# Hand-over from the first dense phase to the second mixer: pool layout of the residual tiles and pacing of the deferred normalisation steps

A Trainium2 kernel in Tile, reviewed for correctness before it was run.

## The reference

~~~python
import math
import jax, jax.numpy as jnp
from jax import lax
import numpy as np
D_MODEL = 1024
BATCH = 1
SEQ = 1024
DEPTH = 2
GRID_W = 64
NUM_MIXERS = 2
HEAD_DIM = 64
MIX_WIDTH = D_MODEL
A_HEADS = MIX_WIDTH // HEAD_DIM
A_WIN_ROWS = 8
A_WIN_COLS = 16
B_Q_HEADS = MIX_WIDTH // HEAD_DIM
B_KV_HEADS = 4
B_QBLK = 128
ROPE_THETA = 10000.0
ROPE_SECTION = HEAD_DIM // 2
PLE_DIM = 256
NORM_EPS = 1e-6
kernel_name = "hybrid_natten_gqa_axial_rope_encoder"
def rms_norm(x, g):
    xf = x.astype(jnp.float32)
    y = xf * lax.rsqrt(jnp.mean(xf * xf, axis=-1, keepdims=True) + NORM_EPS)
    return (y * g.astype(jnp.float32)).astype(x.dtype)
def _na_indices(rows):
    win_r = min(A_WIN_ROWS, rows)
    win_c = A_WIN_COLS
    r = np.arange(rows)
    c = np.arange(GRID_W)
    rs = np.clip(r - win_r // 2, 0, rows - win_r)
    cs = np.clip(c - win_c // 2, 0, GRID_W - win_c)
    key_r = rs[:, None] + np.arange(win_r)[None, :]
    key_c = cs[:, None] + np.arange(win_c)[None, :]
    idx = key_r[:, None, :, None] * GRID_W + key_c[None, :, None, :]
    idx = idx.reshape(rows, GRID_W, win_r * win_c).astype(np.int32)
    dr = (key_r - r[:, None] + (A_WIN_ROWS - 1)).astype(np.int32)
    dc = (key_c - c[:, None] + (A_WIN_COLS - 1)).astype(np.int32)
    return idx, dr, dc
def mixer_a(h, w_in, rpb, w_out):
    b, s, _ = h.shape
    rows = s // GRID_W
    idx_np, dr, dc = _na_indices(rows)
    nk = idx_np.shape[-1]
    proj = h @ w_in
    q, k, v, gate = jnp.split(proj, 4, axis=-1)
    to_heads = lambda t: t.reshape(b, s, A_HEADS, HEAD_DIM).transpose(0, 2, 1, 3)
    q, k, v = to_heads(q), to_heads(k), to_heads(v)
    bias = rpb[:, dr[:, None, :, None], dc[None, :, None, :]]
    bias = bias.reshape(A_HEADS, rows, GRID_W, nk).transpose(1, 0, 2, 3)
    q_blk = q.reshape(b, A_HEADS, rows, GRID_W, HEAD_DIM).transpose(2, 0, 1, 3, 4)
    idx = jnp.asarray(idx_np)
    scale = 1.0 / math.sqrt(HEAD_DIM)
    def row_block(args):
        qb, ib, bb = args
        flat = ib.reshape(-1)
        kg = jnp.take(k, flat, axis=2).reshape(b, A_HEADS, GRID_W, nk, HEAD_DIM)
        vg = jnp.take(v, flat, axis=2).reshape(b, A_HEADS, GRID_W, nk, HEAD_DIM)
        sc = jnp.einsum('bhqd,bhqnd->bhqn', qb, kg).astype(jnp.float32) * scale
        sc = sc + bb.astype(jnp.float32)[None]
        pr = jax.nn.softmax(sc, axis=-1).astype(vg.dtype)
        return jnp.einsum('bhqn,bhqnd->bhqd', pr, vg)
    o = lax.map(row_block, (q_blk, idx, bias))
    o = o.transpose(1, 0, 3, 2, 4).reshape(b, s, MIX_WIDTH)
    return (o * jax.nn.silu(gate)) @ w_out
def _axial_rope(seq):
    t = jnp.arange(seq)
    row = (t // GRID_W).astype(jnp.float32)
    col = (t % GRID_W).astype(jnp.float32)
    n_freq = ROPE_SECTION // 2
    inv = jnp.power(ROPE_THETA, -jnp.arange(n_freq, dtype=jnp.float32) * 2.0 / ROPE_SECTION)
    ang_r = row[:, None] * inv[None, :]
    ang_c = col[:, None] * inv[None, :]
    return jnp.cos(ang_r), jnp.sin(ang_r), jnp.cos(ang_c), jnp.sin(ang_c)
def _rotate(x, cos, sin):
    x1, x2 = jnp.split(x, 2, axis=-1)
    return jnp.concatenate([x1 * cos - x2 * sin, x2 * cos + x1 * sin], axis=-1)
def _apply_axial_rope(x, tabs):
    cos_r, sin_r, cos_c, sin_c = tabs
    xf = x.astype(jnp.float32)
    xr = _rotate(xf[..., :ROPE_SECTION], cos_r, sin_r)
    xc = _rotate(xf[..., ROPE_SECTION:], cos_c, sin_c)
    return jnp.concatenate([xr, xc], axis=-1).astype(x.dtype)
def mixer_b(h, w_in, q_norm_g, k_norm_g, w_out):
    b, s, _ = h.shape
    group = B_Q_HEADS // B_KV_HEADS
    kv_w = B_KV_HEADS * HEAD_DIM
    proj = h @ w_in
    q, k, v, gate = jnp.split(proj, [MIX_WIDTH, MIX_WIDTH + kv_w, MIX_WIDTH + 2 * kv_w], axis=-1)
    q = rms_norm(q.reshape(b, s, B_Q_HEADS, HEAD_DIM), q_norm_g).transpose(0, 2, 1, 3)
    k = rms_norm(k.reshape(b, s, B_KV_HEADS, HEAD_DIM), k_norm_g).transpose(0, 2, 1, 3)
    v = v.reshape(b, s, B_KV_HEADS, HEAD_DIM).transpose(0, 2, 1, 3)
    tabs = _axial_rope(s)
    q = _apply_axial_rope(q, tabs)
    k = _apply_axial_rope(k, tabs)
    nb = s // B_QBLK
    q_blk = q.reshape(b, B_KV_HEADS, group, nb, B_QBLK, HEAD_DIM).transpose(3, 0, 1, 2, 4, 5)
    scale = 1.0 / math.sqrt(HEAD_DIM)
    def q_block(qb):
        sc = jnp.einsum('bkgqd,bksd->bkgqs', qb, k).astype(jnp.float32) * scale
        pr = jax.nn.softmax(sc, axis=-1).astype(v.dtype)
        return jnp.einsum('bkgqs,bksd->bkgqd', pr, v)
    o = lax.map(q_block, q_blk)
    o = o.transpose(1, 0, 4, 2, 3, 5).reshape(b, s, MIX_WIDTH)
    return (o * jax.nn.silu(gate)) @ w_out
def setup_inputs(seed: int = 0) -> dict:
    key = jax.random.key(seed)
    ks = jax.random.split(key, 16)
    n_a = (DEPTH + NUM_MIXERS - 1) // NUM_MIXERS
    n_b = DEPTH // NUM_MIXERS
    kv_w = B_KV_HEADS * HEAD_DIM
    b_in_w = 2 * MIX_WIDTH + 2 * kv_w
    nrm = lambda k, shape, fan: jax.random.normal(k, shape, jnp.float32) * (fan ** -0.5)
    gain = lambda k, shape: 1.0 + 0.05 * jax.random.normal(k, shape, jnp.float32)
    return {
        "x": jax.random.normal(ks[0], (BATCH, SEQ, D_MODEL), jnp.float32),
        "p": jax.random.normal(ks[1], (DEPTH, BATCH, SEQ, PLE_DIM), jnp.float32),
        "norm_g": gain(ks[2], (DEPTH, D_MODEL)),
        "a_w_in": nrm(ks[3], (n_a, D_MODEL, 4 * MIX_WIDTH), D_MODEL),
        "a_rpb": 0.1 * jax.random.normal(ks[4], (n_a, A_HEADS, 2 * A_WIN_ROWS - 1, 2 * A_WIN_COLS - 1), jnp.float32),
        "a_w_out": nrm(ks[5], (n_a, MIX_WIDTH, D_MODEL), MIX_WIDTH),
        "b_w_in": nrm(ks[6], (n_b, D_MODEL, b_in_w), D_MODEL),
        "b_q_norm": gain(ks[7], (n_b, HEAD_DIM)),
        "b_k_norm": gain(ks[8], (n_b, HEAD_DIM)),
        "b_w_out": nrm(ks[9], (n_b, MIX_WIDTH, D_MODEL), MIX_WIDTH),
        "ple_norm_g": gain(ks[10], (DEPTH, D_MODEL)),
        "ple_w_gate": nrm(ks[11], (DEPTH, D_MODEL, D_MODEL), D_MODEL),
        "ple_w_proj": nrm(ks[12], (DEPTH, PLE_DIM, D_MODEL), PLE_DIM),
        "final_norm_g": gain(ks[13], (D_MODEL,)),
    }
def reference(x, p, norm_g, a_w_in, a_rpb, a_w_out, b_w_in, b_q_norm, b_k_norm,
              b_w_out, ple_norm_g, ple_w_gate, ple_w_proj, final_norm_g):
    for i in range(DEPTH):
        h = rms_norm(x, norm_g[i])
        j = i // NUM_MIXERS
        if i % NUM_MIXERS == 0:
            y = mixer_a(h, a_w_in[j], a_rpb[j], a_w_out[j])
        else:
            y = mixer_b(h, b_w_in[j], b_q_norm[j], b_k_norm[j], b_w_out[j])
        x = x + y
        g = jax.nn.sigmoid(rms_norm(x, ple_norm_g[i]) @ ple_w_gate[i])
        x = x + g * (p[i] @ ple_w_proj[i])
    return rms_norm(x, final_norm_g)
_drawn_inputs = setup_inputs
def setup_inputs(seed=0):
    import zlib
    import numpy as np
    out = dict(_drawn_inputs(seed))
    spreads = {}
    factors = {'norm_g': 7.064, 'a_rpb': 8.0, 'b_q_norm': 8.0, 'b_k_norm': 8.0, 'ple_norm_g': 122.44}
    for name, (base, spread) in spreads.items():
        noise = np.random.default_rng([zlib.crc32(name.encode()), seed]).standard_normal(out[name].shape)
        drawn = base * np.exp(spread * noise) if base else spread * noise
        out[name] = __import__('jax').numpy.asarray(drawn.astype(out[name].dtype))
    for name, factor in factors.items():
        out[name] = (out[name] * factor).astype(out[name].dtype)
    return out
~~~

## The kernel before

This version deadlocked:

~~~text
DeadlockException: Deadlock detected!
Tile d_7053 (needed by I-7054, InstMatmult from kernel.py::270) is waiting for a slot of tag 'd' (without tag= or offset=, a tile's tag is its name) of pool 'bpd' (bufs=1); all of that tag's slots are held by d_6941.
If the tiles on a line above must be live at the same time, raise bufs= for their tag or give some of them another tag.
  line 1217, in kernel: with tile.TileContext(nc) as tc:
~~~

Parts that the change does not touch are left out, as marked.

~~~python
import math
from contextlib import ExitStack
import numpy as np
import concourse.bass as bass
import concourse.tile as tile
from concourse import mybir
from concourse._compat import with_exitstack
from concourse.masks import make_identity
F32 = mybir.dt.float32
F32R = mybir.dt.float32r
BF16 = mybir.dt.bfloat16
I32 = mybir.dt.int32
AF = mybir.ActivationFunctionType
ALU = mybir.AluOpType
AX = mybir.AxisListType
PSUM = bass.MemoryType.PSUM
DRAM = bass.MemoryType.DRAM
NT = 8
KC = 8
D = 1024
HD = 64
NH = 16
EPS = 1e-6
BIG = 1e30
WSLOTS = 4
CA = (1.0, 0.5, 1.25, 1.0, 0.75)
CB = (1.25, 1.0, 2.0, 0.5, 1.0)
CN = (1.5, 0.0, 1.0, 1.0, 1.5)
DG, DR, DQ, DY, NP = 1, 2, 2, 1, 8
KT, KN = 2, 4
DO = (2, 3)
DD = ((3, 2), (3, 2))
DT = (5, 2)
FIN = (4, 4)
HOLD = 2
DP = 1
KD, KS = 3, 4
QD = (2, 5, 8)
QS_AT = 5
QO = (4, 6)
AGE, LAG = 3, 3
YS = (11, 11)
YLOAD_A, YLOAD_B = 1, 118
OPEN3 = 5
TAGS_A = [("th", 512, 2), ("tb", 640, 2), ("th", 512, 2), ("G", 512, 3)]
TAGS_B = [("th", 512, 2)]
# ... lines 47 to 63 left out
UNIT = {n: i for i, n in enumerate(weight_units())}
# ... lines 65 to 68 left out
def lay_out(inp):
    g = {k: np.asarray(v) for k, v in inp.items()}
    W = np.empty((len(UNIT), 128, 1024), np.float32)
# ... lines 72 to 131 left out
def trunk(ctx, tc, x, xT, wts, bias, gains, hgains, mask, rope, out):
    nc = tc.nc
    sync, act, dve, pool, pe = nc.sync, nc.scalar, nc.vector, nc.gpsimd, nc.tensor
    glob = ctx.enter_context(tc.tile_pool(name="glob", bufs=1))
    wp1 = ctx.enter_context(tc.tile_pool(name="wp1", bufs=WSLOTS))
    stg = ctx.enter_context(tc.tile_pool(name="stg", bufs=2))
    dram = ctx.enter_context(tc.tile_pool(name="dram", bufs=1, space=DRAM))
    ctx.enter_context(tc.manual_schedule())
    ident = glob.tile([128, 128], F32, name="ident")
    make_identity(nc, ident)
    neghalf = glob.tile([128, 32], F32, name="neghalf")
    pool.memset(neghalf, -0.5)
    HTh = glob.tile([128, NT, KC, 128], F32R, name="HTh")
    HTl = glob.tile([128, NT, KC, 128], F32R, name="HTl")
    GN = glob.tile([128, 5, 8], F32, name="GN")
    rt = glob.tile([128, 8], F32, name="rt")
    R = glob.tile([128, 1024], F32, name="R")
    xD = dram.tile([8, 128, 1024], F32, name="xD")
    yD = [[dram.tile([NT, 128, 8, 128], F32, name=f"yD{l}{c}") for c in "hl"] for l in range(2)]
    ppD = [dram.tile([8, 128, 1024], F32, name=f"ppD{l}") for l in range(2)]
    def bcast(ap, offset, n, parts=128):
        return bass.AP(tensor=ap.tensor, offset=ap.offset + offset, ap=[[0, parts], [1, n]])
    class Weights:
        def __init__(self):
# ... lines 156 to 161 left out
            self.alloc = {1: lambda: [wp1.tile([128, 1024], F32R, name=f"w{c}1") for c in "hl"]}
# ... lines 163 to 168 left out
        def stage(self, force=False, most=2):
            if not force and self.clock - self.last < self.lag:
                return
            while self.staged < len(self.q) and self.staged < self.split + most:
                key, pid = self.q[self.staged]
                s = stg.tile([128, 1024], F32, name="wstage")
# ... lines 175 to 221 left out
    WQ = Weights()
# ... lines 223 to 353 left out
    def head_end(sb, h, hf, rs, Ops, ylive, layer, gg, talloc):
        pair = h // 2
        b = (h % 2) * 64
        if h % 2 == 0:
            Y = sb.tile([128, 512], F32, name="Y", bufs=2)
            rb = sb.tile([128, 512], F32, name="rb", bufs=2)
            r8 = sb.tile([128, 8], F32, name="r8", bufs=4)
# ... lines 361 to 365 left out
        def rows():
            r8T = sb.tile([128, 32], F32, name="r8T", bufs=2)
            dve.transpose(r8T.rearrange("p (a c) -> p a c", a=4), r8[:, None].to_broadcast([128, 4, 8]))
            rD = dram.tile([8, 128], F32, name="rD", bufs=4)
# ... lines 370 to 404 left out
        G = gg.pop((pair, hf))
# ... lines 406 to 429 left out
    def gate_items(key, pair, hf, alloc, sb, gg):
        def evac(ps):
            th = sb.tile([128, 512], F32, name="th", bufs=2)
            G = sb.tile([128, 512], F32, name="G", bufs=3)
# ... lines 434 to 440 left out
    def pp_items(l, alloc, sb, tags):
        items = []
        for hf in range(2):
            for cc, th in [(cc, th) for cc in range(4) for th in range(2)]:
                def f(hf=hf, cc=cc, th=th):
# ... lines 446 to 453 left out
                    o = sb.tile([128, width], F32, name=tag, bufs=n)[:, :512]
# ... lines 455 to 462 left out
    def mixer_a():
        with ExitStack() as es:
            one = es.enter_context(tc.tile_pool(name="aone", bufs=1))
            pd = es.enter_context(tc.tile_pool(name="apd", bufs=2, space=PSUM))
            psS = es.enter_context(tc.tile_pool(name="aps", bufs=2, space=PSUM))
            psT = es.enter_context(tc.tile_pool(name="apt", bufs=2, space=PSUM))
            psO = es.enter_context(tc.tile_pool(name="apo", bufs=2, space=PSUM))
            sb = es.enter_context(tc.tile_pool(name="asb", bufs=2))
            V = one.tile([128, NT, 4, 128], F32R, name="V")
            MK = one.tile([128, 5, 128], F32, name="MK")
            def dalloc():
                return pd.tile([128, 512], F32, name="d")
            def valloc():
                return pd.tile([128, 512], F32, name="d")[:, :256]
            gg, ylive = {}, {}
            QS, KA, KB, TB, RS, SP, OP = {}, {}, {}, {}, {}, {}, {}
            later = Later()
            US = [None]
# ... lines 481 to 497 left out
            def qk_evac(h, hf):
                def evac(ps):
                    if hf == 0:
                        QS[h] = qkp.tile([128, 1024], F32R, name="QS")
                        KA[h] = qkp.tile([128, 1024], F32R, name="KA")
                        KB[h] = qkp.tile([128, 1024], F32R, name="KB")
# ... lines 504 to 506 left out
                    raw = sb.tile([128, 512], F32, name="th", bufs=2)
                    dve.tensor_tensor(raw, ps, R[:, s], ALU.mult)
                    def one():
                        act.activation(qs[lo, s], raw[lo], AF.Copy, scale=-0.125)
                        act.activation(ka[hi, s], raw[hi], AF.Copy)
# ... lines 512 to 515 left out
                    def three():
                        pool.tensor_copy(kb[lo, s], kb[hi, s])
                    for i, f in enumerate((one, two, three)):
                        if h == 0:
                            f()
# ... lines 521 to 528 left out
            def bias_in(h):
                u = sb.tile([128, 16, 24], F32, name="u", bufs=1)
                sync.dma_start(u, bias[h].rearrange("p (r c) -> p r c", r=16))
                return u
            def table(h, u):
                tb = sb.tile([128, 640], F32, name="tb").rearrange("p (k c) -> p k c", k=5)
# ... lines 535 to 541 left out
            def f_S(h, j):
                k0, k1 = near(j)
                n = (k1 - k0 + 1) * 128
                ps = psS.tile([128, 512], F32, name="s")
# ... lines 546 to 549 left out
                if j == 0:
                    RS[h] = sb.tile([128, 8], F32, name="rs", bufs=3)
# ... lines 552 to 556 left out
                sp = sb.tile([128, 384], F32, name="sp", bufs=3)
                mn = sb.tile([128, 1], F32, name="mn", bufs=3)
# ... lines 559 to 567 left out
            def f_T(h, j):
# ... lines 569 to 571 left out
                ps = psT.tile([128, 4, 128], F32, name="t")
# ... lines 573 to 578 left out
            def talloc():
                return psT.tile([128, 4, 128], F32, name="t")
            def f_AV(h, kb):
# ... lines 582 to 584 left out
                for hf in range(2):
# ... lines 586 to 589 left out
                    if first:
                        OP[h][hf] = psO.tile([128, 512], F32, name="o")
# ... lines 592 to 597 left out
                    if last:
                        fin = head_end(sb, h, hf, RS[h][:, 4 * hf:4 * hf + 4], OP[h][hf], ylive, 0, gg, talloc)
                        if fin:
                            later.add(FIN[0], fin)
            e2 = es.enter_context(ExitStack())
            ini = e2.enter_context(tc.tile_pool(name="ini", bufs=1))
            stat = one.tile([128, 8], F32, name="stat")
            XT = [[ini.tile([128, 2, 512], F32, name=f"XT{hf}{i}") for i in range(4)] for hf in range(2)]
            xin = e2.enter_context(tc.tile_pool(name="xin", bufs=4))
            X = {}
            def load_t(hf, i):
                sync.dma_start(XT[hf][i], xT[2 * i:2 * i + 2, :, hf * 512:hf * 512 + 512].rearrange("k p t -> p k t"))
            def load(t):
                X[t] = xin.tile([128, D], F32, name="X")
                sync.dma_start(X[t], x[t])
            def square(t):
                junk = ini.tile([128, D], BF16, name="junk")
# ... lines 615 to 669 left out
            banks = [psS.tile([128, 512], F32, name="s") for _ in range(2)]
# ... lines 671 to 680 left out
            qkp = es.enter_context(tc.tile_pool(name="qkp", bufs=2))
            ptp = es.enter_context(tc.tile_pool(name="ptp", bufs=1))
            PTh = ptp.tile([128, NT * 3, 128], F32R, name="PTh")
            PTl = ptp.tile([128, NT * 3, 128], F32R, name="PTl")
# ... lines 685 to 689 left out
            WQ.alloc[3] = lambda: [qkp.tile([128, 1024], F32R, name=n) for n in ("KA", "KB")]
# ... lines 691 to 741 left out
    def mixer_b(pend):
        with ExitStack() as es:
            qtp = es.enter_context(tc.tile_pool(name="qtp", bufs=3))
            vp = es.enter_context(tc.tile_pool(name="vp", bufs=3))
            kp = es.enter_context(tc.tile_pool(name="kp", bufs=3))
            one = es.enter_context(tc.tile_pool(name="bone", bufs=1))
            sb = es.enter_context(tc.tile_pool(name="bsb", bufs=2))
            pd = es.enter_context(tc.tile_pool(name="bpd", bufs=1, space=PSUM))
            psS = es.enter_context(tc.tile_pool(name="bps", bufs=2, space=PSUM))
            psT = es.enter_context(tc.tile_pool(name="bpt", bufs=2, space=PSUM))
            psO = es.enter_context(tc.tile_pool(name="bpo", bufs=1, space=PSUM))
            PTh = one.tile([128, NT, 256], F32R, name="PTh")
            PTl = one.tile([128, NT, 256], F32R, name="PTl")
            def dalloc():
                if pro[0]:
                    pro[1] += 1
                    if pro[1] % 2 == 0:
                        return psO.tile([128, 512], F32, name="o")
                return pd.tile([128, 512], F32, name="d")
            gg, ylive = {}, {}
            KA, KB, V, QT, QST, P, RS, OP = {}, {}, {}, {}, {}, {}, {}, {}
            later = Later()
            pro = [False, 0]
            def qalloc():
                pro[1] += 1
                if pro[0] and pro[1] % 2 == 0:
                    return psO.tile([128, 512], F32, name="o")[:, :256]
                return pd.tile([128, 512], F32, name="d")[:, :256]
            def rope_in(dst, raw, tab, eng):
                nh = raw.shape[1] // 64
                t2 = sb.tile([128, 256], F32, name="t2", bufs=1)[:, :nh * 64]
# ... lines 773 to 782 left out
            def load_tab(kind, t):
                tab = sb.tile([128, 2, 64], F32, name="tab", bufs=2)
                sync.dma_start(tab, ropeD[kind, t])
                return tab
            def sumsq(ps, nh, ss):
                t1 = sb.tile([128, 256], F32, name="t1", bufs=1)[:, :nh * 64]
# ... lines 789 to 792 left out
            def finish_norm(ss, tiles):
                wk = sb.tile([128, 96], F32, name="wk", bufs=1)
# ... lines 795 to 808 left out
            def q_items(g, eng):
                keys = [("bq", g, 0), ("bq", g, 1)]
                items = []
                st = {}
                for t in range(NT):
                    def evac(ps, t=t):
                        if t % 4 == 0:
                            QT[g, t // 4] = qtp.tile([128, 4, 256], F32, name="qt")
                        if t == 0:
                            st["ss"] = sb.tile([128, 32], F32, name="ss")
                        tab = st.pop("tab")
                        raw = QT[g, t // 4][:, t % 4]
                        act.activation(raw, ps, AF.Copy, scale=rt[:, t:t + 1])
                        red = sumsq(raw, 4, st["ss"][:, 4 * t:4 * t + 4])
                        def rot():
                            red()
                            rope_in(raw, raw, tab, eng)
                        post.add(DR, rot)
                        us = normed(t)
                        if us:
                            finish_norm(st["ss"][:, 4 * us[0]:4 * t + 4],
                                        [(QT[g, u // 4][:, u % 4], st["ss"][:, 4 * u:4 * u + 4]) for u in us])
                    def alloc(t=t):
                        st["tab"] = load_tab(0, t)
                        return qalloc()
                    items += proj_N(keys, t, 256, alloc, evac, release=keys if t == NT - 1 else ())
                return items
            def k_stack(i, raw, hf):
                ps = psT.tile([128, 4, 128], F32, name="t")
                for t in range(4):
                    pe.transpose(ps[:, t], raw[:, 4 * hf + t], ident)
                s = slice(hf * 512, (hf + 1) * 512)
                kr = sb.tile([128, 512], F32, name="th")
                act.activation(kr, ps.rearrange("p t c -> p (t c)"), AF.Copy)
                def own(j):
                    o = slice(64 * j, 64 * j + 64)
                    ka, kb = KA[2 * i + j], KB[2 * i + j]
                    act.activation(ka[o, s], kr[o], AF.Copy)
                    post.add(DQ, lambda: dve.tensor_tensor(kb[o, s], kr[o], ka[o, s], ALU.subtract))
                def oth(j):
                    o, x = slice(64 * j, 64 * j + 64), slice(64 - 64 * j, 128 - 64 * j)
                    ka, kb = KA[2 * i + j], KB[2 * i + j]
                    pool.tensor_copy(ka[x, s], ka[o, s])
                    post.add(DQ, lambda: pool.tensor_copy(kb[x, s], kb[o, s]))
                for j in range(2):
                    post.add(KD * j, lambda j=j: own(j))
                    post.add(KD * j + 1, lambda j=j: oth(j))
            def kv_items(i, eng):
                keys = [("bkv", i, 0), ("bkv", i, 1)]
                items = []
                st = {}
                for t in range(NT):
                    def evac(ps, t=t):
                        if t == 0:
                            st["raw"] = qtp.tile([128, NT, 128], F32, name="qt")
                            for j in range(2):
                                V[2 * i + j] = vp.tile([128, NT, 128], F32R, name="V")
                                KA[2 * i + j] = kp.tile([128, 1024], F32R, name="KA")
                                KB[2 * i + j] = kp.tile([128, 1024], F32R, name="KB")
                            st["ss"] = sb.tile([128, 32], F32, name="ss")[:, :16]
                        tab = st.pop("tab")
                        raw = st["raw"]
                        kv = sb.tile([128, 512], F32, name="th")[:, :256]
                        act.activation(kv, ps, AF.Copy, scale=rt[:, t:t + 1])
                        red = sumsq(kv[:, :128], 2, st["ss"][:, 2 * t:2 * t + 2])
                        vs = []
                        for j in range(2):
                            v = V[2 * i + j][:, t]
                            c = kv[:, 128 + 64 * j:192 + 64 * j]
                            act.activation(v[:, :64], c, AF.Copy)
                            vs.append((v, c))
                        def rot():
                            red()
                            rope_in(raw[:, t], kv[:, :128], tab, eng)
                            for v, c in vs:
                                eng.tensor_tensor(v[:, 64:], c, v[:, :64], ALU.subtract)
                        post.add(DR, rot)
                        us = normed(t)
                        if us:
                            finish_norm(st["ss"][:, 2 * us[0]:2 * t + 2],
                                        [(raw[:, u], st["ss"][:, 2 * u:2 * u + 2]) for u in us])
                    def alloc(t=t):
                        st["tab"] = load_tab(1, t)
                        return qalloc()
                    items += proj_N(keys, t, 256, alloc, evac, release=keys if t == NT - 1 else ())
                for hf in range(2):
                    items.append((lambda hf=hf: k_stack(i, st["raw"], hf), 450.0))
                return items
            def q_stack(pair, hf):
                g = pair // 2
                ps = psT.tile([128, 4, 128], F32, name="t")
                c = slice((pair % 2) * 128, (pair % 2) * 128 + 128)
                for t in range(4):
                    pe.transpose(ps[:, t], QT[g, hf][:, t, c], ident)
                raw = sb.tile([128, 512], F32, name="th")
                act.activation(raw, ps.rearrange("p t c -> p (t c)"), AF.Copy)
                for j in range(2):
                    own, oth = slice(64 * j, 64 * j + 64), slice(64 - 64 * j, 128 - 64 * j)
                    qs = sb.tile([128, 512], F32R, name="QS", bufs=3)
                    QST[2 * pair + j, hf] = qs
                    def high(qs=qs, own=own, oth=oth):
                        act.activation(qs[own], raw[own], AF.Copy)
                        post.add(DQ, lambda: dve.tensor_tensor(qs[oth], raw[own], qs[own], ALU.subtract))
                    if pro[0]:
                        high()
                    else:
                        post.add(QO[j], high)
            WQ.alloc[3] = lambda: [kp.tile([128, 1024], F32R, name=n) for n in ("KA", "KB")]
            steps = [(2 * p + j, hf, t) for p in range(8) for hf in range(2) for j in range(2) for t in range(4)]
            def f_S(h, hf, t):
                g = h // 4
                ps = psS.tile([128, 1024], F32, name="s")
                qt = QST[h, hf][:, t * 128:(t + 1) * 128]
                for kk, kt in enumerate((KA[g], KB[g])):
                    for c in range(2):
                        mm(ps[:, c * 512:(c + 1) * 512], qt, kt[:, c * 512:(c + 1) * 512], kk == 0, kk == 1)
                if t == 0:
                    RS[h, hf] = sb.tile([128, 4], F32, name="rs", bufs=3)
                mn = sb.tile([128, 1], F32, name="mn", bufs=3)
                dve.tensor_reduce(mn, ps, axis=AX.X, op=ALU.min)
                P[h, hf, t] = (ps, mn)
            def f_E(h, hf, t):
                ps, mn = P[h, hf, t]
                p = sb.tile([128, 1024], F32, name="P")
                act.activation(p, ps, AF.Exp, bias=mn, scale=-1.0, accum_out=RS[h, hf][:, t:t + 1])
                P[h, hf, t] = p
            def f_T(h, hf, t):
                p = P.pop((h, hf, t))
                c = slice((t % 2) * 128, (t % 2) * 128 + 128)
                for b in range(2):
                    ps = psT.tile([128, 4, 128], F32, name="t")
                    for i in range(4):
                        k = 4 * b + i
                        pe.transpose(ps[:, i], p[:, k * 128:(k + 1) * 128], ident)
                    ks = slice(4 * b, 4 * b + 4)
                    act.activation(PTh[:, ks, c], ps, AF.Copy)
                    dve.tensor_tensor(PTl[:, ks, c], ps, PTh[:, ks, c], ALU.subtract)
            def talloc():
                return psO.tile([128, 512], F32, name="o").rearrange("p (t c) -> p t c", t=4)
            def f_AV(h, hf, t):
                if t == 1:
                    OP[h, hf] = psO.tile([128, 512], F32, name="o")
                o = OP[h, hf][:, (t - 1) * 128:(t + 1) * 128]
                for k in range(NT):
                    mm(o, V[h // 4][:, k], PTh[:, k], t == 1 and k == 0, False)
                for k in range(NT):
                    mm(o, V[h // 4][:, k], PTl[:, k], False, t == 3 and k == NT - 1)
                if t == 3:
                    fin = head_end(sb, h, hf, RS[h, hf], OP.pop((h, hf)), ylive, 1, gg, talloc)
                    if fin:
                        later.add(FIN[1], fin)
            pro[0] = True
            kv, qi = kv_items(0, dve), q_items(0, dve)
            glue = lambda f: (f, 0.0)
            pre = kv[:-2] + qi[:6] + kv[-2:-1] + qi[6:10] + kv[-1:] + qi[10:14]
            fill = qi[14:] + [d for hf in range(2) for d in gate_items("bg", 0, hf, dalloc, sb, gg)]
            pre += [glue(lambda: q_stack(0, 0))] + fill[:5]
            pre += [glue(lambda: f_S(*steps[0]))] + fill[5:6] + [glue(lambda: f_E(*steps[0]))] + fill[6:7]
            pre += [glue(lambda: f_S(*steps[1]))] + fill[7:]
            for i, d in enumerate(pre):
                d[0]()
                for _ in range(5 if i < 5 else 1):
                    if pend:
                        pend.pop(0)(lambda: psT.tile([128, 4, 128], F32, name="t"))
                pulse()
            assert not pend
            pro[0] = False
            for g in range(4):
                att = []
                for n in range(32 * g, 32 * g + 32):
                    h, hf, t = steps[n]
                    av = n >= 2 and n % 2 == 0
                    w = CB if av else CN
                    att.append((later.tick, w[0]))
                    if av:
                        att.append((lambda n=n: f_AV(*steps[n - 1]), w[1]))
                    te = [(lambda n=n: f_T(*steps[n]), w[2])]
                    if n + 1 < len(steps):
                        te.append((lambda n=n: f_E(*steps[n + 1]), w[3]))
                    if n % 2 == 0:
                        te.reverse()
                    att += te
                    if n + 2 < len(steps):
                        att.append((lambda n=n: f_S(*steps[n + 2]), w[4]))
                    m = n + QS_AT
                    if m % 8 == 0 and m < len(steps):
                        hn, fn, _ = steps[m]
                        att.append((lambda hn=hn, fn=fn: q_stack(hn // 2, fn), 0.0))
                    if YLOAD_B <= n < YLOAD_B + NT:
                        att.append((lambda t=n - YLOAD_B: load_y(1, t), 0.0))
                if g == 3:
                    att.append((lambda: f_AV(*steps[-1]), CB[1]))
                def gates(p):
                    return [i for hf in range(2) for i in gate_items("bg", p, hf, dalloc, sb, gg)]
                dense = []
                if g > 0:
                    dense += left
                if g < 3:
                    qi = q_items(g + 1, pool)
                    kv = kv_items(1, pool) if g == 1 else [None, None]
                    dense += kv[:-2] + qi[:KS] + [k for k in kv[-2:-1] if k] + qi[KS:8] + [k for k in kv[-1:] if k] + gates(2 * g + 1) + qi[8:]
                    left = gates(2 * g + 2)
                else:
                    WQ.cap[3] = 2
                    dense += gates(2 * g + 1) + pp_items(1, dalloc, sb, TAGS_B)
                mix(att, dense, hold=HOLD if g == 3 else 0)
            post.flush()
            later.flush()
            WQ.cap[3] = 0
    def dense_phase(l):
        with ExitStack() as es:
            wp2 = es.enter_context(tc.tile_pool(name=f"wp2{l}", bufs=WSLOTS))
            one = es.enter_context(tc.tile_pool(name="done", bufs=1))
            sb = es.enter_context(tc.tile_pool(name="dsb", bufs=2))
            ps_d = es.enter_context(tc.tile_pool(name="dps", bufs=6, space=PSUM))
            ps_t = es.enter_context(tc.tile_pool(name="dpt", bufs=2, space=PSUM))
            XR = [one.tile([128, 8, 512], F32, name=f"XR{hf}") for hf in range(2)]
            rg = one.tile([128, 8], F32, name="rg")
            RG = one.tile([128, 1024], F32, name="RG")
            WQ.alloc[2] = lambda: [wp2.tile([128, 1024], F32R, name=f"w{c}2") for c in "hl"]
            WQ.cap[2] = WSLOTS
            for c in range(4):
                WQ.get(("out", l, c))
            xs = xT if l == 0 else xD
            soon = Later()
            def alloc():
                return ps_d.tile([128, 512], F32, name="d")
            def talloc():
                return ps_t.tile([128, 4, 128], F32, name="t")
            def load_x(hf, c):
                cs = slice(hf * 512, hf * 512 + 512)
                sync.dma_start(XR[hf][:, c], xs[c, :, cs])
            def sums(acc, n, ms, talloc):
                ps = talloc()
                for i in range(n):
                    pe.transpose(ps[:, i], acc[:, i * 128:(i + 1) * 128], ident)
                dve.reduce_sum(ms, ps[:, :n], axis=AX.X)
            def take(r, dst, talloc):
                n = r.shape[1]
                ps = talloc()
                spread(ps, r)
                act.activation(dst, ps[:, :n].rearrange("p t c -> p (t c)"), AF.Copy)
            rest = []
            def group(kind, ta, tb, final, to, gi):
                n = tb - ta
                w = n * 128
                hf = ta // 4
                cols = slice(ta * 128, tb * 128)
                tail = final and tb == NT
                acc = glob.tile([128, 512], F32, name="acc", bufs=2)[:, :w]
                ms = glob.tile([128, 4], F32, name="ms", bufs=2)[:, :n]
                X = XR[hf][:, :, (ta - 4 * hf) * 128:(tb - 4 * hf) * 128]
                PP, PS = {}, {}
                def load_pp(c):
                    if kind == "ple" and c < 8:
                        PP[c] = sb.tile([128, 512], F32, name="pp", bufs=3)[:, :w]
                        sync.dma_start(PP[c], ppD[l][c, :, cols])
                def square(c):
                    xr = X[:, c]
                    if c == 0:
                        act.activation(acc, xr, AF.Square)
                        return
                    sq = sb.tile([128, 512], F32, name="sq")[:, :w]
                    act.activation(sq, xr, AF.Square)
                    if tail and c == 7:
                        return sq
                    pool.tensor_tensor(acc, acc, sq, ALU.add)
                def evac(c, ps):
                    xr = X[:, c]
                    if kind == "out":
                        dve.tensor_tensor(xr, ps, xr, ALU.add)
                        soon.add(2, lambda: square(c))
                        return
                    th = sb.tile([128, 512], F32, name="th")[:, :w]
                    dve.tensor_tensor(th, ps, RG[:, cols], ALU.mult)
                    act.activation(th, th, AF.Tanh, scale=0.5)
                    def gated():
                        dve.scalar_tensor_tensor(th, th, 1.0, PP[c], op0=ALU.add, op1=ALU.mult)
                        dve.tensor_tensor(xr, th, xr, ALU.add)
                        if l == 0:
                            sync.dma_start(xD[c, :, cols], xr)
                        if tail and c == 7:
                            end(square(c))
                            return
                        square(c)
                        if final:
                            soon.add(1, lambda: act.activation(xr, xr, AF.Copy, scale=GN[:, 4, c:c + 1]))
                    if tail and c == 7:
                        gated()
                    else:
                        soon.add(2, gated)
                def end(sq):
                    ps = talloc()
                    for i in range(n):
                        pe.transpose(ps[:, i], acc[:, i * 128:(i + 1) * 128], ident)
                    for i in range(n):
                        pe.transpose(ps[:, n + i], sq[:, i * 128:(i + 1) * 128], ident)
                    dve.reduce_sum(ms, ps.rearrange("p (s t) c -> p t s c", s=2), axis=AX.XY)
                    xr = X[:, 7]
                    act.activation(xr, xr, AF.Copy, scale=GN[:, 4, 7:8])
                    roots(ms, rt[:, ta:tb])
                    ps = talloc()
                    spread(ps, rt[:, ta:tb])
                    rr = ps[:, :n].rearrange("p t c -> p (t c)")
                    act.activation(R[:, cols], rr, AF.Copy)
                    for a, b, q in ((0, 3, sync), (3, 6, act)):
                        dve.tensor_tensor(X[:, a:b], X[:, a:b], rr[:, None].to_broadcast([128, b - a, w]), ALU.mult)
                        q.dma_start(out[a:b, :, cols].rearrange("c p t -> p c t"), X[:, a:b])
                    pool.tensor_tensor(X[:, 6:8], X[:, 6:8], R[:, cols][:, None].to_broadcast([128, 2, w]), ALU.mult)
                    sync.dma_start(out[6:8, :, cols].rearrange("c p t -> p c t"), X[:, 6:8])
                def norm(talloc, ta=ta, tb=tb, acc=acc, n=n, ms=ms, to=to):
                    sums(acc, n, ms, talloc)
                    roots(ms, to[0][:, ta:tb])
                def turn(talloc, ta=ta, tb=tb, cols=cols, to=to):
                    take(to[0][:, ta:tb], to[1][:, cols], talloc)
                def store(cols=cols, w=w):
                    for c in range(0, 8, 2):
                        xr = X[:, c:c + 2]
                        rr = R[:, cols][:, None].to_broadcast([128, 2, w])
                        eng = pool if c == 6 else dve
                        def f(c=c, xr=xr, rr=rr, eng=eng):
                            eng.tensor_tensor(xr, xr, rr, ALU.mult)
                            sync.dma_start(out[c:c + 2, :, cols].rearrange("c p t -> p c t"), xr)
                        soon.add(1 + c, f)
                parts = [(c, i) for c in range(8) for i in range(2)]
                if kind == "out" and ta == 0:
                    parts = [(c, 0) for c in range(4)] + [(c, 1) for c in range(4)] + parts[8:]
                    load_x(0, 0)
                    load_x(0, 1)
                load_pp(0)
                load_pp(1)
                for m, (c, i) in enumerate(parts):
                    if kind == "out" and m < 14 and m % 2 == 0:
                        nx = m // 2 + 2
                        if nx < 8:
                            load_x(hf, nx)
                        elif hf == 0:
                            load_x(1, nx - 8)
                    if i == 0:
                        PS[c] = alloc()[:, :w]
                    key = (kind, l, c)
                    wh, wl = WQ.get(key)
                    for k in range(4 * i, 4 * i + 4):
                        cw = slice(k * 128, (k + 1) * 128)
                        split3(PS[c], wh[:, cw], wl[:, cw], HTh[:, ta:tb, k, :], HTl[:, ta:tb, k, :], k == 0, k == KC - 1)
                    if i == 1:
                        if tb == NT:
                            WQ.done(key)
                        evac(c, PS.pop(c))
                        load_pp(c + 2)
                    if tail and c == 7 and i == 1:
                        break
                    WQ.pump()
                    soon.tick()
                    if rest:
                        rest.pop(0)(talloc)
                    if l == 0 and kind == "out" and ta == 0 and m == 9:
                        rope_tables(sb)
                if tail:
                    return
                if not final:
                    for c in range(8):
                        rest.append(lambda talloc, c=c, hf=hf, gi=gi: put(XR[hf][:, c], gi, hf, c))
                    rest.insert(5, norm)
                    rest.append(turn)
                else:
                    rest.extend([lambda talloc: None, lambda talloc: None, norm, lambda talloc: None, turn, lambda talloc, f=store: f()])
            for kind in ("out", "ple"):
                final = kind == "ple" and l == 1
                to = (rg, RG) if kind == "out" else (rt, R)
                gi = 2 * l + (1 if kind == "out" else 2)
                groups = [(0, 4), (4, 6), (6, 8)] if final else [(0, 4), (4, 8)]
                for ta, tb in groups:
                    group(kind, ta, tb, final, to, gi)
            soon.flush()
            WQ.cap[2] = 0
            return rest
    def rope_tables(sb):
        hg = sb.tile([128, 512], F32, name="pp", bufs=3)
        sync.dma_start(hg[:, :256], bcast(hgains, 0, 256))
        cs = sb.tile([128, 1024], F32, name="xn", bufs=3)
        sync.dma_start(cs.rearrange("p (i t d) -> p i t d", i=2, t=NT), rope)
        for kind in range(2):
            ro = sb.tile([128, 1024], F32, name="xn", bufs=3)
# ... lines 1193 to 1202 left out
    ropeD = dram.tile([2, NT, 128, 2, 64], F32, name="ropeD")
# ... lines 1204 to 1207 left out
NAMES = ["x", "xT", "wts", "bias", "gains", "hgains", "mask", "rope"]
def kernel(**inputs):
# ... lines 1210 to 1213 left out
    aps = [nc.dram_tensor(f"in_{n}", arrays[n].shape, mybir.dt.from_np(arrays[n].dtype), kind="ExternalInput").ap()
           for n in NAMES]
    aps.append(nc.dram_tensor("out", (8, 128, 1024), F32, kind="ExternalOutput").ap())
# ... lines 1217 to 1221 left out
~~~

## The change

The last half of layer 0's normalised activations is still being written into `HTh`/`HTl` when the grouped-query mixer starts, so those steps are handed over as `pend` and interleaved with the first projections. Each residual half `XR0` and `XR1` gets a pool of its own. The half that the deferred steps still read then no longer ties up memory that the mixer needs at once. The deferred steps are also spread more thinly, two after each of the first two items and one after each later item, so that ScalarE and VectorE are not blocked by a burst.

~~~diff
--- before.py
+++ after.py
@@ -966,9 +966,9 @@
             pre += [glue(lambda: f_S(*steps[0]))] + fill[5:6] + [glue(lambda: f_E(*steps[0]))] + fill[6:7]
             pre += [glue(lambda: f_S(*steps[1]))] + fill[7:]
             for i, d in enumerate(pre):
                 d[0]()
-                for _ in range(5 if i < 5 else 1):
+                for _ in range(2 if i < 2 else 1):
                     if pend:
                         pend.pop(0)(lambda: psT.tile([128, 4, 128], F32, name="t"))
                 pulse()
             assert not pend
@@ -1017,13 +1017,13 @@
             WQ.cap[3] = 0
     def dense_phase(l):
         with ExitStack() as es:
             wp2 = es.enter_context(tc.tile_pool(name=f"wp2{l}", bufs=WSLOTS))
+            XR = [es.enter_context(tc.tile_pool(name=f"xr{hf}", bufs=1)).tile([128, 8, 512], F32, name=f"XR{hf}") for hf in range(2)]
             one = es.enter_context(tc.tile_pool(name="done", bufs=1))
             sb = es.enter_context(tc.tile_pool(name="dsb", bufs=2))
             ps_d = es.enter_context(tc.tile_pool(name="dps", bufs=6, space=PSUM))
             ps_t = es.enter_context(tc.tile_pool(name="dpt", bufs=2, space=PSUM))
-            XR = [one.tile([128, 8, 512], F32, name=f"XR{hf}") for hf in range(2)]
             rg = one.tile([128, 8], F32, name="rg")
             RG = one.tile([128, 1024], F32, name="RG")
             WQ.alloc[2] = lambda: [wp2.tile([128, 1024], F32R, name=f"w{c}2") for c in "hl"]
             WQ.cap[2] = WSLOTS
~~~

## The check

The check is the build for the chip, then a run in the instruction-level simulator with its race detector on. The run must end, and the outputs must be finite and agree with the reference within bounds. The ways it can end:

A. it passes
B. a data race: two accesses to the same memory (SBUF, PSUM or DRAM) that nothing orders, a PSUM bank conflict among them
C. a semaphore race: a wait that different increments can meet, or an increment or clear that is not ordered with a wait and can change what the wait sees
D. deadlock or hang: instructions wait on each other for ever, whether the build finds the cycle, the simulator stops, or the run times out
E. NaN or inf turns up in an output or on the way
F. wrong values: finite, but they differ from the reference by more than the check allows
G. a read of memory that was never written or still holds another tile's data, or an access out of bounds
H. the build refuses the kernel: no space, an operand or instruction that the hardware rules do not allow, or a check of the builder such as low-precision accumulation
I. the chip stops the program with an error

## The review, before the run

**Why the old version stuck.** `d_6941` is the PSUM tile of projection t=0. `qalloc` alternates between `pd` and `psO`, so the next `pd` tile is t=2. The only reader of t=0's bank is `act.activation(kv, ps, ...)`, which writes `th` in pool `bsb`. The deferred `put` steps read `XR[1]`, which lived in pool `done`. If `bsb` waits for all of `done`, the `kv` copy waits for `put` steps that come later in the same manually ordered streams. That is a cycle and fits the message.

**Layout now, in KiB per partition above the common base.**
- Dense phase: `wp2` 2 tags × 4 × 4 = 0–32, `xr0` 32–48, `xr1` 48–64, then `done` (`rg`, `RG`) and `dsb`.
- Mixer B: `qtp` 0–12, `vp` 12–24, `kp` 2 × 3 × 4 = 24–48, `bone` (`PTh`, `PTl`, 8 each) 48–64, then `bsb`.
- `xr1` therefore lies exactly under `bone`. `PTh`/`PTl` are first written in `f_T`, which runs only in the attention loop, after `assert not pend`.
- `bsb` covers only `done` and `dsb`. No deferred step reads those: for kind "ple", `to = (rt, R)`, and `acc`, `ms`, `rt` and `R` are in `glob`.
- `kp` covers `wp2` and `xr0`. The `put` steps for half 0 are consumed inside the ple group (4,8).

**Number of deferred steps.** The last ple group of layer 0 leaves eight `put`, one `norm` at index 5 and one `turn`, so ten. Earlier remainders of ten fit into the 16 parts of the following group. The assert holds.

**Pacing.** The pops after items 0 to 7 are 2, 2, 1, 1, 1, 1, 1, 1, which is ten. The slices `qi[KS:8]`, `qi[8:]` and `qi[14:]` point to 16 items for eight t, so each t likely takes two items.
- Items 0–7 cover t=0..3, which read only `HTh`/`HTl` of half 0.
- `put7` runs after item 6. Item 8 is the first to read t=4.
- `norm` runs after item 3. `rt[:, 4:5]` is first read by `turn` after item 7, and then by the evacuation in item 9.
- `turn` fills the upper half of `R` after item 7; the gates read it much later.

With one item per t, items 4–6 would read stale activations and the values would be wrong. The slices speak against that.

**Other buffers.**
- `psT`: `norm` and `turn` each take tiles from `bpt` (two slots). `k_stack` comes only after the pend list is empty. Safe.
- `pd`/`psO`: t=2 needs t=0's ScalarE copy. Before that copy ScalarE has at most `put0` and `put1`, which need only `XR1` and free columns of `HTh`/`HTl`. No cycle.
- `th`, `tab`, `t1`, `t2`: their `post` timing follows `pulse()`, not the pops. Unchanged.
- `XR1` reads after its pool closes: the release depends on all accessors, as the old deadlock itself suggests, so `PTh` waits for them. No race.
- Layer 1: `XR0` and `XR1` keep their addresses. The smaller pools wait for fewer predecessors (`kp` and `bone` respectively) than the old joint pool did.
- Space: total SBUF is unchanged and PSUM is untouched. Shapes, dtypes and arithmetic are unchanged.
- `soon.flush()` runs inside the dense phase, so the final `gated`/`square` steps precede the handed-over `put` and `norm`.

**Least trusted place.** The overlap of `xr1` with `bone` and of `bsb` with `done`. It depends on the pools being stacked in opening order and waiting only for the pools they overlap. If `bsb` still waited on `xr1`, the same deadlock would return. The sizes agree to the KiB, which closes this as far as the code can. The omitted bodies of `put`, `proj_N` and `Weights` are the remaining uncertainty.

Chances: A 74%, B 3%, C 1%, D 12%, E 1%, F 5%, G 2%, H 2%, I 0%.

Forecast: A

## The result

The version read memory that it had not written, or went out of bounds.

~~~text
RuntimeError: Attempt to read data for sbuf tensor XR1_5631 (id: 655) accessed memory that's potentially conflicting with
  - QS_4769 (line 501, id: 549)
~~~

## The repair

A later version passed the same check. Against the failing version:

~~~diff
--- before.py
+++ after.py
@@ -1132,19 +1132,19 @@
                         soon.add(1 + c, f)
                 parts = [(c, i) for c in range(8) for i in range(2)]
                 if kind == "out" and ta == 0:
                     parts = [(c, 0) for c in range(4)] + [(c, 1) for c in range(4)] + parts[8:]
                     load_x(0, 0)
                     load_x(0, 1)
                 load_pp(0)
                 load_pp(1)
                 for m, (c, i) in enumerate(parts):
-                    if kind == "out" and m < 14 and m % 2 == 0:
+                    if kind == "out" and m % 2 == 0:
                         nx = m // 2 + 2
                         if nx < 8:
                             load_x(hf, nx)
                         elif hf == 0:
                             load_x(1, nx - 8)
                     if i == 0:
                         PS[c] = alloc()[:, :w]
                     key = (kind, l, c)
                     wh, wl = WQ.get(key)
~~~

## Why

The fault is a load that is never issued. In kind "out", the residual chunks of `XR[hf]` come from DRAM through `load_x`, prefetched two chunks ahead by these lines:

`if kind == "out" and m < 14 and m % 2 == 0:`
`nx = m // 2 + 2`
`if nx < 8: load_x(hf, nx)`, and otherwise, for `hf == 0`, `load_x(1, nx - 8)`.

Count the group with `ta == 0`. `parts` has 4 + 4 + 8 = 16 entries, so m runs from 0 to 15.
- Before the loop, `load_x(0, 0)` and `load_x(0, 1)` are issued.
- m = 0, 2, 4, 6, 8, 10 give nx = 2 to 7, which are chunks 2 to 7 of half 0.
- m = 12 gives nx = 8, which is `load_x(1, 0)`.
- m = 14 would give nx = 9, which is `load_x(1, 1)`. The term `m < 14` excludes it.

Count the group with `ta == 4`. It has no loads before the loop, because those stand under `ta == 0`. Here m = 0 to 10 load chunks 2 to 7 of half 1. At m = 12, nx is 8 and `hf` is 1, so nothing is issued.

Half 1 therefore receives chunks 0 and 2 to 7. `XR[1][:, 1]` is written by nothing.

Its first access is in `evac`, at m = 3 of that second group (c = 1, i = 1): `dve.tensor_tensor(xr, ps, xr, ALU.add)`. This reads `xr` before the same instruction writes it. The bytes still belong to an older tile, and the simulator refuses the read.

The message fits. It names `XR1` as the tensor being read and `QS` from line 501 as the earlier owner. Counting from the mark "lines 481 to 497 left out", line 501 is `QS[h] = qkp.tile(...)` in `mixer_a`. So the read is in layer 0's dense phase, right after mixer A. Every other chunk of `XR1` has a load ahead of its `evac`, which leaves only chunk 1.

The change did not create this. The prefetch condition stands outside its diff and was already there in the version that deadlocked. A deadlock over slots is found while the kernel is built, so that version never reached the simulator. The new pools and pacing let the build finish, and the older fault then showed. The pool move may decide which older tile lies under the chunk, but it does not decide whether the chunk is loaded.

The repair is one line: `m < 14` is removed. In the first group, m = 14 now issues `load_x(1, 1)`. In the second group, m = 14 gives nx = 9 with `hf` = 1, so nothing is added. One load per dense phase is what the repair adds, and it is the missing one. It cures the fault: the data that the add needs now arrives. The later version passed with the pool and pacing lines as they were, so they are not the cause of this failure, and they no longer deadlock.

The message does not print the reading instruction. That it is the add follows from the count. Which part of `QS` lies under the chunk is not computed here. Layer 1's dense phase runs the same lines and would miss the same load; the failing run stopped earlier, so that was not run.

## On a chip

By the code, yes: a chip without this checker would add whatever bytes lie in `XR[1][:, 1]` in place of `xT[1, :, 512:1024]`. The residual in chunk 1 (128 of the features) for token columns 512 to 1023 would then be wrong, and the norms and projections after it with it. This was not run on a chip.

## The review in hindsight

The review traced who reads `XR1` and which pool lies under it, but did not list the loads that fill it. It closed the rest with "Shapes, dtypes and arithmetic are unchanged." That assumes the unchanged code was sound. The version before had stopped with a deadlock, which is found at build, so that version gave no evidence that any line of its dense phase runs correctly.

The evidence was in view. Tabling the arguments of `load_x` over both groups of kind "out" gives half 0 chunks 0 to 7, but half 1 only 0 and 2 to 7. `m < 14` stops one step short of nx = 9. The review counted the deferred steps trip by trip and did not do the same for these loads. Its remaining doubt went to "The omitted bodies of `put`, `proj_N` and `Weights`", while the fault stood in printed lines.

Its conclusion that no cycle remains after the change held: the later version passed with those lines unchanged.

## What to carry to other kernels

When the version before a change failed at build, its unchanged code has not been run in that form, so review all of it and not just the diff. For a prefetch that runs several steps ahead and crosses from one group into the next, list every chunk that is loaded over all groups and compare with every chunk that is read. A bound on the loop counter at the hand-over can drop exactly one load, and a tile that is updated in place then reads an earlier tile's bytes.
